# A change to a kernel

A Trainium2 kernel in raw Bass. Each change is traced through the code before it is run; then its result is given, and at the end why.

## The inputs

From the reference program:

~~~python
D_MODEL = 1024
BATCH = 1
SEQ = 256
DEPTH = 2
GRID_W = 64
CTX_LEN = 256
N_MIXERS = 2
N_MOD = 9
D_FF = 2816
GMLP_D_FF = 6 * D_MODEL
GMLP_HALF = GMLP_D_FF // 2
CHUNK = 128
GMLP_GROUPS = 8
HEAD_DIM = 128
N_HEADS = D_MODEL // HEAD_DIM
N_KV_HEADS = 2
Q_DIM = N_HEADS * HEAD_DIM
KV_DIM = N_KV_HEADS * HEAD_DIM
ROPE_THETA = 10000.0
Q_BLOCK = 128
LN_EPS = 1e-5
RMS_EPS = 1e-6
ALPHA = (2.0 * DEPTH) ** 0.25
BETA = (8.0 * DEPTH) ** -0.25
N_A = (DEPTH + 1) // 2
N_B = DEPTH // 2
EPS = 1e-6
NEG_INF = -1e30
HEAD_DIM_2 = 64
ATT_HEADS = 8
ATT_WIDTH = ATT_HEADS * HEAD_DIM_2
MOBA_BLOCK = 256
MOBA_TOPK = 3
MOBA_Q_CHUNK = 32
CONV_WIDTH = 256
CONV_GROUPS = 4
CONV_KERNEL = 31
GLA_HEADS = 4
GLA_DK = 64
GLA_DV = 64
GLA_KWIDTH = GLA_HEADS * GLA_DK
GLA_VWIDTH = GLA_HEADS * GLA_DV
GLA_GATE_RANK = 16
GLA_TAU = 16.0
GLA_CHUNK = 64
MIX_WIDTH = ATT_WIDTH + CONV_WIDTH + GLA_VWIDTH
FFN_RES = 0.5
_drawn_inputs = setup_inputs
def setup_inputs(seed=0):
    out = dict(first_inputs(seed))
    for name, value in second_inputs(seed + 1).items():
        if name != "x":
            out[name + "_2"] = value
    return out
def setup_inputs(seed=0):
    import zlib
    import numpy as np
    out = dict(_drawn_inputs(seed))
    spreads = {}
    factors = {'ctx': 4.063,
     'b_mod': 3.234,
     'gmlp_ln_g': 8.0,
     'gmlp_ln_b': 8.0,
     'gmlp_b_s': 8.0,
     'attn_q_norm': 8.0,
     'attn_k_norm': 8.0,
     'ffn1_norm_2': 5.497,
     'mix_norm_2': 3.299,
     'q_norm_2': 8.0,
     'k_norm_2': 8.0,
     'conv_b_2': 8.0,
     'conv_norm_g_2': 19.009,
     'conv_norm_b_2': 49.742,
     'gla_gate_b_2': 7.935,
     'gla_out_norm_2': 7.383,
     'ffn2_norm_2': 5.323}
    for name, (base, spread) in spreads.items():
        noise = np.random.default_rng([zlib.crc32(name.encode()), seed]).standard_normal(out[name].shape)
        drawn = base * np.exp(spread * noise) if base else spread * noise
        out[name] = __import__('jax').numpy.asarray(drawn.astype(out[name].dtype))
    for name, factor in factors.items():
        out[name] = (out[name] * factor).astype(out[name].dtype)
    return out
~~~

## The kernel

This version passes the check below. Parts that the changes do not touch are left out, as marked.

~~~python
from contextlib import ExitStack
import numpy as np
import concourse.bass as bass
from concourse import mybir
P = 128
B2 = 6
F32 = mybir.dt.float32
F32R = mybir.dt.float32r
I32 = mybir.dt.int32
ALU = mybir.AluOpType
ACT = mybir.ActivationFunctionType
AX = mybir.AxisListType
D = 1024
KD = D // P
T = 256
# ... lines 16 to 24 left out
HEADS, KV_HEADS, HD = 8, 2, 128
QKV = (HEADS + 2 * KV_HEADS) * HD
M_HEADS, M_HD = 8, 64
G_HEADS, G_D = 4, 64
# ... lines 29 to 37 left out
CW = 256
def plan():
    subs = []
    for l in range(DEPTH):
# ... lines 42 to 44 left out
        subs.append(dict(block=1, layer=l, kind="ffn", part=0, streams=both, post=both))
        subs.append(dict(block=1, layer=l, kind=mixer, part=1, streams=both, post=(0,) if last else both))
        subs.append(dict(block=1, layer=l, kind="ffn", part=2, streams=(0,) if last else both,
                         post=(0,) if last else both))
    for l in range(DEPTH):
        for part, kind in enumerate(("ffn", "mix", "ffn")):
            subs.append(dict(block=2, layer=l, kind=kind, part=part, streams=(0,), post=(0,)))
    n = dict(unit=FIRST, inq=FIRST, h=FIRST, sg=0, group=0, pre=0, tr=0, item=0, mix=0)
    for i, s in enumerate(subs):
# ... lines 54 to 81 left out
    return subs
class Items(list):
    def __init__(self, block):
        self.d, self.masked = (HD, False) if block == 1 else (M_HD, True)
        n = HEADS if block == 1 else M_HEADS
        super().__init__((h, t, (t + 1) * P if self.masked else 2 * T) for h in range(n) for t in range(TT))
        self.scale = self.d ** -0.5
class Stages:
    def __init__(self, sem, names):
        self.sem, self.names, self.at = sem, names.split(), 0
# ... lines 92 to 94 left out
    def skip(self, name):
        assert self.names[self.at] == name, (name, self.names[self.at])
        self.at = (self.at + 1) % len(self.names)
    def wait(self, eng, name, turn):
        eng.wait_ge(self.sem, turn * len(self.names) + self.names.index(name) + 1)
class Steps:
    def __init__(self, eng, sem, start=0):
        self.eng, self.sem, self.n, self.loop = eng, sem, start, None
    def value(self, n=None):
        n = self.n if n is None else n
        return n if self.loop is None else n + self.loop[0] * self.loop[1]
# ... lines 106 to 113 left out
    def enter(self, i, each):
        self.loop = (i, each)
        self.first = self.n
    def leave(self, times):
        i, each = self.loop
        assert self.n - self.first == each, (self.n - self.first, each)
        self.n, self.loop = self.first + each * times, None
def program(nc, ins, out, subs):
    u_end = subs[-1]["n_unit"] + dict(ffn=33, gmlp=72, attn=12, mix=16)[subs[-1]["kind"]]
    with ExitStack() as ctx:
        def sb(name, shape, dt=F32):
            return ctx.enter_context(nc.sbuf_tensor(name, shape, dt))
        def sem(name):
            return ctx.enter_context(nc.semaphore(name))
        x = sb("x", [P, 2, TT, D])
# ... lines 129 to 131 left out
        mraw = sb("mraw", [P, 2, 2, D])
        acc = sb("acc", [P, 2, D])
        biasrow = sb("biasrow", [P, D])
        gate = sb("gate", [P, 2, D])
        lnp = sb("lnp", [P, 2, D])
        modc = sb("modc", [P, 2, 3, 2, KD])
        prea = sb("prea", [P, 2, KD])
        gaincol = sb("gaincol", [P, KD])
        cvec = sb("cvec", [P, 3, KD])
        svec = sb("svec", [P, 3, KD])
        sg = sb("sg", [P, 2, 512])
        ht = sb("ht", [P, 2, 512])
        ident = sb("ident", [P, P])
        ones = sb("ones", [P, P])
# ... lines 146 to 159 left out
        cgh_, cgl_ = sb("cgh", [P, KD * 16], F32R), sb("cgl", [P, KD * 16], F32R)
        cgh, cgl = cgh_[:], cgl_[:]
        def alias(*shapes):
            with ExitStack() as a:
                return [a.enter_context(nc.sbuf_tensor(n, s, d)) for n, s, d in shapes]
        xh, xl = alias(("xh", [P, KD, 2 * T], F32R), ("xl", [P, KD, 2 * T], F32R))
        qt_t, kt_t, qeo, sc_t, kvs, sts, cg_t = alias(
            ("qt_t", [64, G_HEADS, T], F32), ("kt_t", [64, G_HEADS, T], F32), ("qeo", [64, 2, G_HEADS, T], F32),
            ("sc_t", [P, TT * G_HEADS, P], F32), ("kvs", [64, G_HEADS, 4, G_D], F32),
            ("sts", [64, G_HEADS, 3, G_D], F32), ("cg_t", [32, T], F32))
        q2, k2, tm2, ch_t, cacc, ctok, cw_t = alias(
            ("q2", [64, M_HEADS, T], F32), ("k2", [64, M_HEADS, T], F32), ("tm2", [P, 2, 1024], F32),
            ("ch_t", [P, 2, T + 32], F32), ("cacc", [P, 2, T], F32), ("ctok", [P, TT, 256], F32),
# ... lines 173 to 178 stand in the diff
                                     ("v1", [P, GM_HALF], F32), ("gb", [P, 2, GM_GROUP], F32))
        v = (v0, v1)
        ql, kvc, _, qt1, kt1, tm1 = alias(("ql", [P, TT, QKV], F32), ("kvc", [P, TT, 2 * KV_HEADS * HD], F32),
                                        ("at_z", [P, TT, D], F32), ("qt1", [P, HEADS, T], F32),
                                        ("kt1", [P, KV_HEADS, 2 * T], F32), ("tm1", [P, 2, 1280], F32))
        proj, om, gg, e1, e2, e3, kt, ke = alias(
            ("proj", [P, TT, 3072], F32), ("om", [P, TT, D], F32), ("gg", [P, TT, 256], F32),
            ("e1", [P, TT, 256], F32), ("e2", [P, TT, 256], F32), ("e3", [P, TT, 256], F32),
            ("kt", [P, TT, 256], F32), ("ke", [P, 2, TT, 256], F32))
        bsrow = mraw[0:1, 0, 0]
        ps = ctx.enter_context(nc.psum_tensor("ps", [P, 8, 512], F32))
# ... lines 190 to 197 left out
        hst = place[:, 1808:1856].rearrange("p (a b) -> p a b", a=8)
        hmv = place[:, 1856:1872].rearrange("p (a b) -> p a b", a=8)
        hrs = place[:, 1872:1880]
        tm_ang = place[:, 1880:1944].rearrange("p (t f) -> p t f", t=TT)
        ang = place[:, 384:512].rearrange("p (a t f) -> p a t f", a=2, t=TT)
        wraw_full = [sem("wraw_full0"), sem("wraw_full1")]
        whi_done, wlo_done = sem("whi_done"), sem("wlo_done")
# ... lines 205 to 210 stand in the diff
        pair_free = sem("pair_free")
        sg_ready, h_ready = sem("sg_ready"), sem("h_ready")
        y_evac = sem("y_evac")
        x_ready, z_ready = sem("x_ready"), sem("z_ready")
        tr_done = sem("tr_done")
        tr_act, tr_dve = sem("tr_act"), sem("tr_dve")
        x_mod = sem("x_mod")
# ... lines 218 to 221 left out
        in_full, ident_ready, svec_ready = sem("in_full"), sem("ident_ready"), sem("svec_ready")
# ... lines 223 to 239 left out
        block = ctx.enter_context(nc.Block())
        def mod_of(s):
            w, b = ("w_mod", "b_mod") if s["block"] == 1 else ("ada_w_2", "ada_b_2")
            return ins[w][s["layer"]].rearrange("(p j) n -> p j n", j=KD), ins[b], 3 * D * s["part"]
        def conds(s):
            return (0, 1)[:len(s["streams"])]
        def ffn_w(s):
            l = s["layer"]
            if s["block"] == 1:
# ... lines 249 to 260 left out
        def after(s):
            return subs[s["i"] + 1] if s["i"] + 1 < len(subs) else None
        def loop(eng, n, per, body, steps=None, each=0):
            turns = n // per
            if turns > 1:
                with eng.Fori(0, turns) as i:
                    if steps:
                        steps.enter(i, each)
                    for j in range(per):
                        body(i * per + j, j, i)
                if steps:
                    steps.leave(turns)
            else:
                for j in range(turns * per):
                    body(j, j, 0)
            for j in range(n - turns * per):
                body(turns * per + j, j, turns)
        def split_steps(n, u0, per):
            return (n - per, per) if u0 + n == u_end else (n, 0)
        @block.sync
        def _(sp):
            unit = [FIRST]
            def load_mod(s, sec, q, mu):
                w, b, off = mod_of(s)
                if q == 0:
                    sp.wait_ge(bias_used, sec + (3 * s["i"] + 1))
                    sp.dma_start(biasrow[0:1, :], b[s["layer"]:s["layer"] + 1, bass.ds(sec * D + off, D)])\
                        .then_inc(bias_full, 16)
                sp.wait_ge(mod_used, mu)
                sp.dma_start(mraw[:, q % 2], w[:, 2 * q:2 * q + 2, bass.ds(sec * D + off, D)])\
                    .then_inc(mraw_full[q % 2], 16)
            def load(u, count, halves, by_column=False):
                slot = u % 2
                sp.wait_ge(wlo_done, count)
                for half, a in enumerate(halves):
                    n_a, n_b = a.shape[1], a.shape[2]
                    if by_column:
                        dst = wraw[:, slot].rearrange("p (a t b) -> p a t b", t=2, b=n_b)[:, :, half]
                    else:
                        dst = wraw[:, slot, half * n_a * n_b:(half + 1) * n_a * n_b]\
                            .rearrange("p (a b) -> p a b", a=n_a)
                    sp.dma_start(dst, a).then_inc(wraw_full[slot], 16)
            def phase(n, per, src, mods=None, by_column=False):
                u0 = unit[0]
                def body(idx, j, i):
                    load(u0 + j, idx + u0, src(idx), by_column)
                    if mods is not None:
                        for sec, q in mods_loaded(per, j, i):
                            load_mod(mods, sec, q, sec * 4 + (12 * mods["i"] + q + 1))
                loop(sp, n, per, body)
# ... lines 311 to 316 stand in the diff
                sp.dma_start(cvec[:, k], v.rearrange("(p j) -> p j", j=KD)).then_inc(in_full, 16)
            sp.dma_start(x[:, 0], ins["x"][0].rearrange("(t p) d -> p t d", p=P)).then_inc(in_full, 16)
# ... lines 319 to 325 stand in the diff
                    w_in, w_out = ffn_w(s)
                    w_in = w_in.rearrange("(k p) (t m c) -> p k t m c", p=P, t=2, c=P)
                    w_out = w_out.rearrange("(m p) n -> p m n", p=P)
                    m0 = 0
                    for g, n in enumerate(GROUPS):
                        phase(n, 2 if g else 4, lambda idx: [
                            w_in[:, :, t, bass.ds(idx + m0, 1), :].rearrange("p k m c -> p k (m c)")
                            for t in range(2)], None if g else nxt, by_column=True)
                        phase(n // 2, 2, lambda idx: [w_out[:, bass.ds(idx * 2 + (m0 + kk), 1), :] for kk in range(2)])
                        m0 += n
                elif s["kind"] == "gmlp":
# ... lines 337 to 339 left out
                    for k, c in enumerate(s["streams"]):
                        phase(12, 4, lambda idx: [w_in[:, kk:kk + 4, bass.ds(idx * CW + GM_HALF, CW)]
                                                  for kk in (0, 4)], nxt if k == 0 else None)
                        if k == 0:
                            sp.wait_ge(mod_used, 12 * (s["i"] + 2) + 2)
                            sp.dma_start(bsrow, ins["gmlp_b_s"].rearrange("a g p -> a (g p)")).then_inc(bs_full, 16)
                        u0 = unit[0]
                        def group(idx, j, i):
                            sp.wait_ge(gb_used, idx + (GM_STEPS * k + 1))
                            for b, a in enumerate((lng, lnb)):
                                row = a[bass.ds(idx * GM_GROUP, GM_GROUP)].partition_broadcast(P)
                                sp.dma_start(gb[:, b], row).then_inc(gb_full, 16)
# ... lines 352 to 357 left out
                        loop(sp, GM_STEPS, 1, group)
                        unit[0] += 6 * GM_STEPS
                    sp.wait_ge(w_used, unit[0])
                elif s["kind"] == "attn":
                    for g, name in enumerate(("attn_q_norm", "attn_k_norm")):
                        sp.dma_start(hgain[:, g], ins[name][0].partition_broadcast(P)).then_inc(att_full, 16)
                    for t in range(TT):
                        sp.dma_start(rope[:, t], ins["rope_1"].rearrange("a (t p) d -> p t a d", p=P)[:, t])\
# ... lines 366 to 371 left out
                elif s["kind"] == "mix":
                    w_in = ins["mix_w_in_2"][s["layer"]].rearrange("(k p) n -> p k n", p=P)
                    w_out = ins["mix_w_out_2"][s["layer"]].rearrange("(m p) n -> p m n", p=P)
                    phase(12, 4, lambda idx: [w_in[:, kk:kk + 4, bass.ds(idx * CW, CW)] for kk in (0, 4)], nxt)
                    phase(4, 2, lambda idx: [w_out[:, bass.ds(idx * 2 + kk, 1), :] for kk in range(2)])
            sp.wait_ge(x_ready, subs[-1]["n_pre"] + len(subs[-1]["streams"]) + 1)
            sp.dma_start(out[0].rearrange("(t p) d -> p t d", p=P), x[:, 0]).then_inc(out_full, 16)
            sp.wait_ge(out_full, 16)
        @block.gpsimd
        def _(pool):
            steps = Steps(pool, pstep)
            steps.link(pool.memset(ident[:], 0.0))
            steps.link(pool.affine_select(out=ident[:], in_=ident[:], compare_op=ALU.not_equal, fill=1.0, base=0,
                                          pattern=[[-1, P]], channel_multiplier=1))
            pool.memset(ones[:], 1.0).then_inc(ident_ready, 1)
# ... lines 387 to 397 left out
            def split_h(n, q0, h0, width, at):
                def body(idx, j, i):
                    pool.wait_ge(pair_free, idx + (q0 + 2))
                    split(bass.ds(idx * width + at, width), (q0 + j) % 2, width)
                loop(pool, n, 2, body, steps, 2)
            for s in subs:
                if s["block"] == 2:
                    pool.wait_ge(gain_used, s["i"] - B2)
                    g = ins[{0: "ffn1_norm_2", 1: "mix_norm_2", 2: "ffn2_norm_2"}[s["part"]]][s["layer"]]
# ... lines 407 to 409 left out
                else:
                    pool.wait_ge(ln_used, s["i"])
                    for k, name in enumerate(("ln_g", "ln_b")):
                        pool.dma_start(lnp[:, k], ins[name][s["layer"], s["part"]].partition_broadcast(P))\
# ... lines 414 to 420 left out
                elif s["kind"] == "gmlp":
                    for k, c in enumerate(s["streams"]):
                        u0, q0 = s["n_unit"] + 36 * k + 12, s["n_inq"] + 24 * k + 12
                        power()
                        def group(idx, j, i):
                            pool.wait_ge(w_used, idx * 6 + u0)
                            for q in range(3):
                                pool.wait_ge(pair_free, idx * 3 + (q0 + q + 2))
                                pool.tensor_tensor(scrap[:], mhalf[:, 0:TT], mhalf[:, 0:TT], ALU.add)
                                split(slice(q * 512, (q + 1) * 512), q % 2, 512)
                        loop(pool, GM_STEPS, 1, group, steps, 3)
                elif s["kind"] == "attn":
                    power(nrm[:].rearrange("p a b -> p (a b)"), TT * 16)
                elif s["kind"] == "mix":
                    turn, l = s["n_mix"], s["layer"]
                    pool.wait_ge(x_ready, s["n_pre"] + 1)
                    loads = [(cg_raw.rearrange("p (k c) -> p k c", k=KD),
# ... lines 438 to 440 left out
                             (out_norm, ins["gla_out_norm_2"][l].partition_broadcast(P)),
                             (hgain[:, 0, 0:M_HD], ins["q_norm_2"][l].partition_broadcast(P)),
                             (hgain[:, 1, 0:M_HD], ins["k_norm_2"][l].partition_broadcast(P)),
                             (conv_norm[:, 0], ins["conv_norm_g_2"][l].partition_broadcast(P)),
                             (conv_norm[:, 1], ins["conv_norm_b_2"][l].partition_broadcast(P))]
                    if turn == 0:
                        loads += [(pos[:], ins["positions_2"][0].rearrange("(t p) -> p t", p=P)),
                                  (freqs, ins["rope_freqs_2"][0].partition_broadcast(P))]
                    with nc.allow_non_contiguous_dma("small tables"):
                        for to, a in loads:
                            pool.dma_start(to, a).then_inc(mix_full, 16)
# ... lines 452 to 468 left out
                if s["block"] == 1:
                    for c in s["post"]:
                        power()
        @block.scalar
        def _(act):
# ... lines 474 to 479 left out
            def phase(n, u0, per, evac=None):
# ... lines 481 to 485 left out
                if u0 + n == u_end:
                    loop(act, n - 1, per, body)
                    body(n - 1, (n - 1) % per, 0, False)
                else:
                    loop(act, n, per, body)
            act.wait_ge(in_full, 5 * 16)
            act.activation(svec[:], cvec[:], ACT.Silu).then_inc(svec_ready, 1)
            act.sem_inc(whi_done, FIRST)
            act.wait_ge(wraw_full[0], 16 * FIRST + 32)
            act.activation(wh[:, 0], wraw[:, 0], ACT.Copy).then_inc(whi_done, 1)
            def prepare_half(s, k, c, source=None):
# ... lines 497 to 499 left out
                for kc in range(4):
                    last = act.activation(ptmp[:, c, kc], ps[:, kc // 2, (kc % 2) * T:(kc % 2 + 1) * T], ACT.Identity,
                                          bias=modc[:, s["i"] % 2, 0, c, kc:kc + 1], scale=prea[:, c, kc:kc + 1])
                last.then_inc(tr_act, 1)
                split_input(r, c)
            def split_input(r, c):
                for half, ready in enumerate((tr_act, tr_dve)):
                    act.wait_ge(ready, r + 1)
                    act.activation(xh[:, 4 * half:4 * half + 4, c * T:(c + 1) * T], ptmp[:, c, 4 * half:4 * half + 4],
                                   ACT.Copy).then_inc(pre_hi, 1)
            def copies(u0, q0, to):
                def evac(idx, j, i):
                    pair = (q0 + j) % 2
                    act.wait_ge(w_used, idx + (u0 + 1))
                    act.activation(to[:, :, bass.ds(idx * CW, CW)], ps[:, 2 * pair:2 * pair + 2, 0:CW], ACT.Copy)\
# ... lines 515 to 528 left out
            for s in subs:
                if s["block"] == 2:
# ... lines 531 to 550 left out
                elif s["kind"] == "gmlp":
                    for k, c in enumerate(s["streams"]):
# ... lines 553 to 572 left out
                        loop(act, GM_STEPS, 1, group)
# ... lines 574 to 584 left out
                elif s["kind"] == "mix":
# ... lines 586 to 598 left out
                    stage("softplus", act.activation(e1[:], e1[:], ACT.Ln, bias=ones[:, 0:1]))
# ... lines 600 to 616 left out
                    copy_output(s["n_tr"] + 1)
                    phase(4, u0 + 12, 2)
        @block.vector
        def _(dve):
            steps = Steps(dve, vstep)
            dve.memset(st[:], 0.0).then_inc(gb_used, 1)
            dve.sem_inc(wlo_done, FIRST + 1)
# ... lines 624 to 632 stand in the diff
                dve.wait_ge(mraw_full[q % 2], sec * 32 + 16 * (n // 2 + q // 2 + 1))
                if q == 0:
                    dve.wait_ge(bias_full, sec * 16 + 16 * (3 * s["i"] + 1))
                else:
                    dve.wait_ge(mod_used, sec * 4 + (n + q + 2))
                for jj in range(2):
                    for c in cs:
                        v = 2 if s["block"] == 2 else c
                        op = dve.scalar_tensor_tensor(out=acc[:, c], in0=mraw[:, q % 2, jj],
                                                      scalar=svec[:, v, 2 * q + jj:2 * q + jj + 1],
                                                      in1=biasrow[:] if q == jj == 0 else acc[:, c],
                                                      op0=ALU.mult, op1=ALU.add)
                    if jj == 1:
                        op.then_inc(mod_used, 1)
                    elif q == 0:
                        op.then_inc(bias_used, 1)
                        dve.wait_ge(bias_used, sec + (3 * s["i"] + 2))
                    else:
                        steps.link(op)
            def mod_end(s, sec):
                dve.wait_ge(cols_ready, sec + (3 * s["i"] + 1))
                nc_ = len(conds(s))
                dst = modc[:, s["i"] % 2, bass.ds(sec, 1), 0:nc_, :].rearrange("p a c k -> p (a c k)")
                dve.tensor_copy(dst, ps[:, 4, 0:nc_ * KD]).then_inc(mcol_done, 1)
# ... lines 657 to 661 left out
            def phase(n, u0, per, evac=None, mods=None, marks=0):
                def body(idx, j, i, split=True):
                    if split:
                        split_next(u0 + idx) if isinstance(idx, int) else split_next(u0 + j, i, per)
                    if mods is not None:
                        for sec, q in mods_taken(per, j, i):
                            mod_unit(mods, sec, q)
                    if evac:
                        evac(idx, j, i)
                    if mods is not None and section_done(per, j, i) is not None:
                        mod_end(mods, section_done(per, j, i))
                each = marks + (3 if mods is not None else 0)
                if u0 + n == u_end:
                    loop(dve, n - 1, per, body, steps, each)
                    body(n - 1, (n - 1) % per, 0, False)
                else:
                    loop(dve, n, per, body, steps, each)
            def factors(s):
                b, nc_ = s["i"] % 2, len(conds(s))
                dve.wait_ge(mcol_done, 3 * s["i"] + 3)
                if s["block"] == 1:
                    op = dve.tensor_scalar(prea[:, 0:nc_], modc[:, b, 1, 0:nc_], 1.0, None, ALU.add)
                else:
                    dve.wait_ge(gain_full, 16 * (s["i"] - B2 + 1))
                    op = dve.scalar_tensor_tensor(out=prea[:, 0], in0=modc[:, b, 1, 0], scalar=1.0, in1=gaincol[:],
                                                  op0=ALU.add, op1=ALU.mult)
                op.then_inc(x_mod, 1)
                dve.wait_ge(x_mod, s["i"] + 1)
                if s["block"] == 2:
                    dve.sem_inc(gain_used, 1)
            def split_input(r, c):
                for half in range(2):
                    dve.wait_ge(pre_hi, 2 * r + 1 + half)
                    at = slice(4 * half, 4 * half + 4)
                    dve.tensor_tensor(xl[:, at, c * T:(c + 1) * T], ptmp[:, c, at],
                                      xh[:, at, c * T:(c + 1) * T].bitcast(F32), ALU.subtract).then_inc(pre_ready, 1)
            def prepare_half(s, k, c):
                r = s["n_tr"] + k
                dve.wait_ge(tr_done, r + 1)
                for kc in range(4, 8):
                    last = dve.tensor_scalar(ptmp[:, c, kc], ps[:, kc // 2, (kc % 2) * T:(kc % 2 + 1) * T],
                                             prea[:, c, kc:kc + 1], modc[:, s["i"] % 2, 0, c, kc:kc + 1],
                                             ALU.mult, ALU.add)
# ... lines 705 to 707 left out
            def gates(s):
                dve.wait_ge(gate_ps, s["i"] + 1)
                for c in range(len(s["post"])):
                    op = dve.tensor_scalar(gate[:, c], ps[:, 4 + 2 * c:6 + 2 * c].rearrange("p a b -> p (a b)"),
                                           0.5 if s["kind"] == "ffn" else 1.0, None, ALU.mult)
                steps.link(op)
            def take_y(s, streams, bank0, u, first):
                dve.wait_ge(w_used, u)
                for k, c in enumerate(streams):
                    for t in range(TT):
                        b = bank0 + 4 * k + 2 * t
                        m = steps.mark(dve.tensor_tensor(z[:, t], ps[:, b:b + 2].rearrange("p a b -> p (a b)"),
                                                         gate[:, c], ALU.mult))
                    for t in range(TT):
                        steps.wait(m - 1 + t)
                        op = dve.scalar_tensor_tensor(out=x[:, c, t], in0=x[:, c, t],
                                                      scalar=ALPHA if first and s["block"] == 1 else 1.0,
                                                      in1=z[:, t], op0=ALU.mult, op1=ALU.add)
                        m2 = steps.mark(op)
                    steps.wait(m2)
                dve.sem_inc(y_evac, 1)
            n_power = [0]
            def layer_norm(s):
                dve.wait_ge(ln_full, 32 * (s["i"] + 1))
                for c in s["post"]:
                    for t in range(TT):
                        for half in range(2):
                            m = steps.mark(dve.bn_stats(st[:, t, half], x[:, c, t, half * 512:(half + 1) * 512]))
# ... lines 736 to 739 left out
                    dve.tensor_scalar(rstd[:], mv[:, :, 1], LN_EPS, None, ALU.add).then_inc(var_ready, 1)
# ... lines 741 to 745 left out
                    for k, op in enumerate((ALU.mult, ALU.add)):
# ... lines 747 to 750 left out
                dve.sem_inc(ln_used, 1)
            def root_mean_square(s):
                dve.wait_ge(ssq_ready, TT * (s["i"] - B2 + 1))
                dve.tensor_scalar(rstd[:], rstd[:], 1.0 / D, RMS_EPS, ALU.mult, ALU.add).then_inc(var_ready, 1)
# ... lines 755 to 759 left out
                dve.sem_inc(z_ready, 1)
            def head_squares(src, nh, d, to, buf):
                steps.link(dve.tensor_tensor(buf[:, 0:nh * d], src, src, ALU.mult))
                return steps.mark(dve.reduce_sum(to, buf[:, 0:nh * d].rearrange("p (h d) -> p h d", h=nh), axis=AX.X))
            def head_factors(d):
                steps.link(dve.tensor_scalar(nrm[:], nrm[:], 1.0 / d, RMS_EPS, ALU.mult, ALU.add))
                dve.sem_inc(var_ready, 1)
# ... lines 767 to 772 left out
            def rotate_heads(a, nh, d, cos, sin, buf):
                half = d // 2
                a = a.rearrange("p (h r d) -> p h r d", h=nh, r=2)
                lo, hi = a[:, :, 0], a[:, :, 1]
                c, s_ = (w.unsqueeze(1).broadcast_to([P, nh, half]) for w in (cos, sin))
# ... lines 778 to 783 left out
                steps.link(dve.tensor_tensor(hi, hi, b[:, 0], ALU.add))
            def softmax_items(n0, items, to):
                def maximum(n):
                    h, t, keys = items[n]
                    dve.wait_ge(s_ps, n0 + n + 1)
                    if items.masked:
                        own = ps[:, n % 2, keys - P:keys]
                        steps.link(dve.tensor_tensor(own, own, causal, ALU.add))
# ... lines 792 to 796 left out
                for n, (h, t, keys) in enumerate(items):
# ... lines 798 to 803 left out
                    dve.tensor_scalar(to[:, t, h * items.d:(h + 1) * items.d], ps[:, 4 + n % 2, 0:items.d],
# ... lines 805 to 811 left out
            def rope_tables():
# ... lines 813 to 818 left out
                steps.link(dve.tensor_scalar(k, a, 1.0 / (2 * np.pi), ROUND, ALU.mult, ALU.add))
                steps.link(dve.tensor_scalar(k, k, ROUND, None, ALU.subtract))
                for i, part in enumerate(TURN):
                    steps.link(dve.scalar_tensor_tensor(out=r, in0=k, scalar=-part, in1=r if i else a,
                                                        op0=ALU.mult, op1=ALU.add))
                steps.link(dve.tensor_scalar(k, r, np.pi / 2, None, ALU.add))
                steps.link(dve.tensor_scalar(a, k, np.pi, -2 * np.pi, ALU.is_gt, ALU.mult))
                steps.link(dve.tensor_tensor(k, k, a, ALU.add))
                steps.link(dve.tensor_scalar(ang, ang, PI_BELOW, -PI_BELOW, ALU.min, ALU.max))
                dve.sem_inc(ang_ready, 1)
# ... lines 829 to 843 stand in the diff
            for s in subs:
                nxt = after(s)
                factors(s)
                if s["block"] == 2:
                    root_mean_square(s)
                for k, c in enumerate(s["streams"]):
                    prepare_half(s, k, c)
# ... lines 851 to 868 left out
                elif s["kind"] == "gmlp":
                    for k, c in enumerate(s["streams"]):
# ... lines 871 to 882 left out
                        dve.tensor_scalar(rstd[:], mv[:, :, 1], LN_EPS, None, ALU.add).then_inc(var_ready, 1)
# ... lines 884 to 886 left out
                        def group(idx, j, i):
# ... lines 888 to 893 left out
                            for b, op in enumerate((ALU.mult, ALU.add)):
# ... lines 895 to 898 left out
                            dve.sem_inc(gb_used, 1)
                            dve.sem_inc(vg_ready, 1)
# ... lines 901 to 910 left out
                        loop(dve, GM_STEPS, 1, group, steps, 6)
# ... lines 912 to 938 left out
                elif s["kind"] == "mix":
# ... lines 940 to 987 left out
                    for n in (1, 2):
                        for h in range(G_HEADS):
                            before = kvs[:, h, 0] if n == 1 else sts[:, h, 1]
                            op = dve.scalar_tensor_tensor(out=sts[:, h, n], in0=before, scalar=decay[:, h * 4 + n:h * 4 + n + 1],
                                                          in1=kvs[:, h, n], op0=ALU.mult, op1=ALU.add)
# ... lines 993 to 1035 left out
                    dve.sem_inc(MV.sem, 1)
# ... lines 1037 to 1047 left out
                    steps.link(dve.tensor_scalar(hrs, hmv[:, :, 1], RMS_EPS, None, ALU.add))
                    dve.sem_inc(var_ready, 1)
# ... lines 1050 to 1053 left out
                    for j, op in enumerate((ALU.mult, ALU.add)):
# ... lines 1055 to 1061 left out
                if s["block"] == 1:
                    layer_norm(s)
                dve.sem_inc(x_ready, len(nxt["streams"]) if nxt else 1)
        @block.tensor
        def _(pe):
            def parts(w_hi, w_lo, x_hi, x_lo):
                return (w_hi, x_hi), (w_lo, x_hi), (w_hi, x_lo)
            def columns(s, sec):
                pe.wait_ge(mod_used, sec * 4 + (12 * s["i"] + 6))
                for c in conds(s):
                    for k in range(KD):
                        m = pe.matmul(ps[:, 4, c * KD + k:c * KD + k + 1], acc[:, c, k * P:(k + 1) * P],
                                      ones[:, 0:1], start=True, stop=True)
                m.then_inc(cols_ready, 1)
            def gate_rows(s):
                pe.wait_ge(mcol_done, 3 * s["i"] + 3)
                pe.wait_ge(y_evac, s["n_group"])
                for c in range(len(s["post"])):
                    for half in range(2):
                        m = pe.matmul(ps[:, 4 + 2 * c + half], ones[:], acc[:, c, half * 512:(half + 1) * 512],
                                      start=True, stop=True)
                m.then_inc(gate_ps, 1)
            def transposes(s):
                for k, c in enumerate(s["streams"]):
                    r = s["n_tr"] + k
                    pe.wait_ge(x_ready, s["n_pre"] + k + 1)
                    if s["block"] == 2:
# ... lines 1089 to 1091 left out
                    src = x[:, c] if s["block"] == 1 else z
                    transpose_stream(src)
            def transpose_stream(src):
                for t in range(TT):
                    for kc in range(KD):
                        off = (kc % 2) * T + t * P
                        m = pe.transpose(ps[:, kc // 2, off:off + P], src[:, t, kc * P:(kc + 1) * P], ident[:])
                m.then_inc(tr_done, 1)
            def features(slot, bank, r, tokens, width):
                for k in range(KD):
                    at = slice(k * CW + r * P, k * CW + (r + 1) * P)
                    for p, (a, b) in enumerate(parts(wh[:, slot, at], wl[:, slot, at], xh[:, k, tokens], xl[:, k, tokens])):
                        m = pe.matmul(ps[:, bank, 0:width], a, b, start=k == p == 0, stop=k == KD - 1 and p == 2)
                return m
            def features_phase(n, u0, q0, width, per, mods=None):
                def body(idx, j, i):
# ... lines 1108 to 1110 left out
                    for r in range(2):
                        m = features(slot, 2 * pair + r, r, slice(0, width), width)
                    m.then_inc(w_used, 1)
                    if mods is not None and section_done(per, j, i) is not None:
                        columns(mods, section_done(per, j, i))
                loop(pe, n, per, body)
            def tokens_phase(n, u0, q0, c, per, mods=None):
                def body(idx, j, i):
# ... lines 1119 to 1121 left out
                    for t in range(TT):
                        at = slice(c * T + t * P, c * T + (t + 1) * P)
                        for k in range(KD):
                            w = slice(k * CW, (k + 1) * CW)
                            for p, (b, a) in enumerate(parts(wh[:, slot, w], wl[:, slot, w], xh[:, k, at], xl[:, k, at])):
                                m = pe.matmul(ps[:, 2 * pair + t, 0:CW], a, b, start=k == p == 0,
                                              stop=k == KD - 1 and p == 2)
                    m.then_inc(w_used, 1)
                    if mods is not None and section_done(per, j, i) is not None:
                        columns(mods, section_done(per, j, i))
                loop(pe, n, per, body)
            def out_unit(u, count, width, bank0, chunk0, ready, start=False, stop=False, halves=None):
# ... lines 1134 to 1136 left out
                for t in range(width // P):
                    for kk in range(2):
                        at = slice((chunk0 + kk) * width + t * P, (chunk0 + kk) * width + (t + 1) * P)
                        x_hi, x_lo = halves(chunk0 + kk, t) if halves else (hh[:, at], hl[:, at])
                        for half in range(2):
                            w = slice(kk * D + half * 512, kk * D + (half + 1) * 512)
                            for p, (b, a) in enumerate(parts(wh[:, slot, w], wl[:, slot, w], x_hi, x_lo)):
                                m = pe.matmul(ps[:, bank0 + 2 * t + half], a, b, start=start and kk == p == 0,
                                              stop=stop and kk == 1 and p == 2, skip_group_check=not start and not stop)
                m.then_inc(w_used, 1)
            def add_zero(banks, start):
                for b in banks:
                    for at in range(0, 512, P):
                        m = pe.matmul(ps[:, b, at:at + P], zeros[:], zeros[:], start=start and at == 0, stop=not start,
                                      skip_group_check=True)
# ... lines 1152 to 1157 left out
            def attention(n0, items, q, k, v):
# ... lines 1159 to 1166 left out
                for n, (h, t, keys) in enumerate(items):
# ... lines 1168 to 1170 left out
                    for a in range(0, keys, P):
                        m = pe.transpose(ps[:, 2 + n % 2, a:a + P], sg[:, n % 2, a:a + P], ident[:])
# ... lines 1173 to 1178 left out
                    for c in range(keys // P):
                        m = pe.matmul(ps[:, 4 + n % 2, 0:items.d], ht[:, n % 2, c * P:(c + 1) * P], v(h, c),
                                      start=c == 0, stop=c == keys // P - 1)
                    m.then_inc(o_ps, 1)
            pe.wait_ge(ident_ready, 2)
            pe.wait_ge(ws_full, 16)
            for g in range(SG_GROUPS):
                m = pe.transpose(ps[:, g // 4, (g % 4) * P:(g % 4 + 1) * P],
# ... lines 1187 to 1194 stand in the diff
                gate_rows(s)
                transposes(s)
                pe.wait_ge(pre_ready, 2 * (s["n_tr"] + len(s["streams"])))
                if s["kind"] == "ffn":
                    W = T * len(s["streams"])
                    both = W == 2 * T
                    m0, u0 = 0, s["n_unit"]
                    for g, n in enumerate(GROUPS):
# ... lines 1203 to 1207 left out
                        if g == 0 and nxt:
                            pe.wait_ge(mcol_done, 3 * s["i"] + 6)
# ... lines 1210 to 1213 left out
                elif s["kind"] == "gmlp":
                    for k, c in enumerate(s["streams"]):
# ... lines 1216 to 1220 left out
                        if k == 0 and nxt:
                            pe.wait_ge(mcol_done, 3 * s["i"] + 6)
                        add_zero(range(4, 8), True)
                        def group(idx, j, i):
                            for q in range(3):
# ... lines 1226 to 1230 left out
                                for r in range(2):
                                    features(slot, 2 * pair + r, r, slice(c * T, (c + 1) * T), T)
                                for r in range(2):
                                    m = 2 * q + r
                                    g = idx * 2 + m // 3
                                    for t in range(TT):
                                        to = ps[:, 2 * pair + r, T + t * P:T + (t + 1) * P]
                                        pe.matmul(to, vg[:, t, m * P:(m + 1) * P],
                                                  wst[:, bass.ds(g, 1), :].rearrange("p a b -> p (a b)"),
                                                  start=True, stop=False)
                                        last = pe.matmul(to, ones[0:1, :], bsrow[:, bass.ds(g * P, P)],
# ... lines 1242 to 1246 left out
                        loop(pe, GM_STEPS, 1, group)
                        add_zero(range(4, 8), False).then_inc(y_closed, 1)
                elif s["kind"] == "attn":
# ... lines 1250 to 1254 left out
                    for n in range(HEADS * TT):
                        h, t = divmod(n, TT)
                        pe.transpose(ps[:, n // 4, (n % 4) * P:(n % 4 + 1) * P], ql[:, t, h * HD:(h + 1) * HD], ident[:])
                    for h in range(KV_HEADS):
                        for t in range(2 * TT):
                            src = kvc[:, t] if t < TT else ql[:, t - TT, HEADS * HD:]
                            m = pe.transpose(ps[:, 4 + h, t * P:(t + 1) * P], src[:, h * HD:(h + 1) * HD], ident[:])
# ... lines 1262 to 1264 left out
                    def values(h, c):
                        at = (h // (HEADS // KV_HEADS) + KV_HEADS) * HD
                        src = kvc[:, c] if c < TT else ql[:, c - TT, HEADS * HD:]
                        return src[:, at:at + HD]
# ... lines 1269 to 1274 left out
                elif s["kind"] == "mix":
# ... lines 1276 to 1278 left out
                    for t in range(TT):
                        at = slice(t * P, (t + 1) * P)
                        for k in range(KD):
                            w = slice(k * 16, (k + 1) * 16)
                            for p, (b, a) in enumerate(parts(cgh[:, w], cgl[:, w], xh[:, k, at], xl[:, k, at])):
                                m = pe.matmul(ps[:, 5, t * 16:(t + 1) * 16], a, b, start=k == p == 0,
                                              stop=k == KD - 1 and p == 2)
                    MP.done("cg", m)
                    MV.wait(pe, "cgt", turn)
                    for t in range(TT):
                        m = pe.transpose(ps[0:16, 6, t * P:(t + 1) * P], cg_tok[:, t * 16:(t + 1) * 16], ident[:])
# ... lines 1290 to 1296 left out
                    for t in range(TT):
                        for bank, mask in ((5, tri), (6, suf)):
                            pe.matmul(ps[:, bank, t * T:(t + 1) * T], mask, gg[:, t], start=True, stop=True)
                        for h in range(G_HEADS):
                            at = (h * TT + t) * 2
                            m = pe.matmul(ps[0:64, 7, at:at + 2], gg[:, t, h * G_D:(h + 1) * G_D], tri[:, 63:P:64],
# ... lines 1303 to 1305 left out
                    for bank, src in ((0, e1), (2, kt)):
                        for h in range(G_HEADS):
                            for t in range(TT):
                                at = (h % 2) * T + t * P
                                m = pe.transpose(ps[0:64, bank + h // 2, at:at + P], src[:, t, h * G_D:(h + 1) * G_D], ident[:])
# ... lines 1311 to 1313 left out
                    for t in range(TT):
                        for h in range(G_HEADS):
# ... lines 1316 to 1318 left out
                            for j in range(2):
                                at = (h % 2) * T + (2 * t + j) * G_D
                                m = pe.matmul(ps[0:64, 6 + h // 2, at:at + G_D], ke[:, j, t, h * G_D:(h + 1) * G_D], cv,
# ... lines 1322 to 1324 left out
                    for t in range(TT):
                        for h in range(G_HEADS):
                            to = ps[:, t, h * G_D:(h + 1) * G_D]
                            pe.matmul(to, sc_t[:, t * G_HEADS + h], proj[:, t, 2560 + h * G_D:2560 + (h + 1) * G_D],
                                      start=True, stop=False)
                            for j in range(0 if t else 1, 2):
                                n = 2 * t + j
                                state = kvs[:, h, 0] if n == 1 else sts[:, h, n - 1]
                                m = pe.matmul(to, qeo[:, j, h, t * P:(t + 1) * P], state, start=False, stop=j == 1)
                    MP.done("o", m)
                    MV.wait(pe, "shaped", turn)
                    for g in range(2):
                        for h in range(M_HEADS):
                            for t in range(TT):
                                at = (h % 2) * T + t * P
                                src = proj[:, t, g * 512 + h * M_HD:g * 512 + (h + 1) * M_HD]
                                m = pe.transpose(ps[0:64, 4 * g + h // 2, at:at + P], src, ident[:])
# ... lines 1342 to 1386 left out
~~~

## The check

Each version is built for the chip and then run in the instruction-level simulator with its race detector on. The run must end, and the outputs must be finite and agree with the reference within bounds. A version can fail by a data race, a semaphore race, a deadlock, NaN or inf, wrong values, a read of memory that it has not written, or a refusal by the build. The simulator fills memory that was never written with NaN and refuses most reads of bytes that still belong to an earlier tile. The race detector takes semaphore waits and drains, with what follows from them, as order. Queue order serves between TensorE's matmuls and transposes, except in the row-tile case below; on another engine it does not order a compute instruction's write after an earlier compute instruction's read, whatever the distance. It also counts as data races, when nothing orders them, two engines on one PSUM bank and 32-partition quadrant, reads included; two matmuls from different row tiles of one tiling mode into one bank and quadrant; and two Pool instructions in which different Q7 cores both read or both write the same 16 partitions, the cores being counted from each operand's start partition. A wait on an engine's compute instruction covers its earlier compute instructions. Most reads of SBUF or PSUM bytes last written under another tensor's name are refused, padding included.

## Change 1, to the kernel above

~~~diff
--- before.py
+++ after.py
@@ -173,6 +173,7 @@
             ("cw_t", [P, 2, 32], F32))
         sb("place_of_inputs", [P, 2 * KD * 2 * T])
         hh, hl = alias(("hh", [P, 12 * 512], F32R), ("hl", [P, 12 * 512], F32R))
+        first_w, = alias(("first_w", [P, 6, 2, D], F32))
         ptmp, z = alias(("ptmp", [P, 2, KD, T], F32), ("z", [P, TT, D], F32))
         _, v0, vg, _, v1, gb = alias(("gm_hh", [P, 1536], F32), ("v0", [P, GM_HALF], F32),
                                      ("vg", [P, TT, GM_GROUP], F32), ("gm_hl", [P, 1536], F32),
@@ -205,6 +206,8 @@
         w_used = sem("w_used")
         mraw_full = [sem("mraw_full0"), sem("mraw_full1")]
         mod_used = sem("mod_used")
+        first_full = [sem("first_full%d" % i) for i in range(6)]
+        first_used, first_bias, first_rows = sem("first_used"), sem("first_bias"), sem("first_rows")
         bias_full, bias_used = sem("bias_full"), sem("bias_used")
         cols_ready, mcol_done = sem("cols_ready"), sem("mcol_done")
         gate_ps = sem("gate_ps")
@@ -311,6 +314,9 @@
                 unit[0] += n
             for full in wraw_full:
                 sp.sem_inc(full, 16 * FIRST)
+            for full in mraw_full:
+                sp.sem_inc(full, 64)
+            sp.sem_inc(bias_full, 32)
             for k, name in enumerate(("c", "c_ctx", "c_2")):
                 v = ins[name]
                 v = v.rearrange("a n -> (a n)") if len(v.shape) == 2 else v
@@ -319,7 +325,16 @@
             sp.dma_start(x[:, 1], ins["ctx"][0].rearrange("(t p) d -> p t d", p=P)).then_inc(in_full, 16)
             sp.dma_start(ht[:].rearrange("p a b -> p (a b)").rearrange("p (g q) -> p g q", g=SG_GROUPS),
                          ins["gmlp_w_s"][0].rearrange("g p q -> p g q")).then_inc(ws_full, 16)
-            loop(sp, 12, 4, lambda idx, j, i: load_mod(subs[0], i, j, idx + 1))
+            w, b, off = mod_of(subs[0])
+            sp.dma_start(gate[0:2].rearrange("p a b -> p (a b)"), b[subs[0]["layer"], off:off + 2 * D].partition_broadcast(2))\
+                .then_inc(first_bias, 16)
+            for n in range(8):
+                if n % 2 == 0:
+                    load_mod(subs[0], 2, n // 2, n // 2 + 9)
+                if n >= 6:
+                    sp.wait_ge(first_used, n - 5)
+                at = off + n // 4 * D
+                sp.dma_start(first_w[:, n % 6], w[:, 2 * (n % 4):2 * (n % 4) + 2, at:at + D]).then_inc(first_full[n % 6], 16)
             for s in subs:
                 nxt = after(s)
                 if s["kind"] == "ffn":
@@ -624,9 +639,9 @@
             dve.sem_inc(pair_free, FIRST + 1)
             dve.sem_inc(h_ready, FIRST + 1)
             dve.sem_inc(w_used, FIRST)
-            dve.sem_inc(mod_used, 2)
+            dve.sem_inc(mod_used, 2 + 8)
             steps.link(dve.memset(biasrow[:], 0.0))
-            dve.sem_inc(bias_used, 1)
+            dve.sem_inc(bias_used, 1 + 2)
             def mod_unit(s, sec, q):
                 cs = conds(s)
                 n = 12 * s["i"]
@@ -829,15 +844,24 @@
                 dve.wait_ge(rope2_ready, 1)
             dve.wait_ge(in_full, 5 * 16)
             dve.wait_ge(svec_ready, 1)
-            def first_mods(idx, j, i):
-                mod_unit(subs[0], i, j)
-                if j == 3:
-                    mod_end(subs[0], i)
-            loop(dve, 12, 4, first_mods, steps, 3)
+            for q in range(4):
+                mod_unit(subs[0], 2, q)
             for half in range(2):
                 dve.wait_ge(wst_ps, half + 1)
                 dve.tensor_copy(wst[:, 4 * half:4 * half + 4].rearrange("p a b -> p (a b)"), ps[:, half])\
                     .then_inc(wst_ready, 1)
+            nc_ = len(conds(subs[0]))
+            for sec in range(2):
+                dve.wait_ge(first_used, 4 * (sec + 1))
+                dve.wait_ge(first_bias, 16)
+                dve.tensor_tensor(gate[0:nc_, sec], ps[0:nc_, 4 + 2 * sec:6 + 2 * sec].rearrange("p a b -> p (a b)"),
+                                  gate[0:nc_, sec], ALU.add).then_inc(first_rows, 1)
+            for sec in range(2):
+                dve.wait_ge(cols_ready, sec + 1)
+                dve.tensor_copy(modc[:, 0, sec, 0:nc_], ps[:, 2 + sec, 0:nc_ * KD].rearrange("p (k c) -> p c k", c=nc_))\
+                    .then_inc(mcol_done, 1)
+            dve.sem_inc(cols_ready, 1)
+            dve.sem_inc(mcol_done, 1)
             dve.sem_inc(x_ready, len(subs[0]["streams"]))
             dve.wait_ge(whi_done, FIRST + 1)
             dve.tensor_tensor(wl[:, 0], wraw[:, 0], wh[:, 0].bitcast(F32), ALU.subtract).then_inc(wlo_done, 1)
@@ -1187,8 +1211,25 @@
                                  ht[:, g // 4, (g % 4) * P:(g % 4 + 1) * P], ident[:])
                 if g % 4 == 3:
                     m.then_inc(wst_ps, 1)
-            for sec in range(3):
-                columns(subs[0], sec)
+            pe.wait_ge(svec_ready, 1)
+            cs = slice(2, 3) if subs[0]["block"] == 2 else slice(0, 2)
+            nc_ = len(conds(subs[0]))
+            for n in range(8):
+                sec, q = divmod(n, 4)
+                pe.wait_ge(first_full[n % 6], 16 * (n // 6 + 1))
+                for half in range(2):
+                    for jj in range(2):
+                        m = pe.matmul(ps[0:nc_, 4 + 2 * sec + half], svec[:, cs, 2 * q + jj],
+                                      first_w[:, n % 6, jj, half * 512:(half + 1) * 512],
+                                      start=q == jj == 0, stop=q == 3 and jj == 1)
+                m.then_inc(first_used, 1)
+            for sec in range(2):
+                pe.wait_ge(first_rows, sec + 1)
+                for kc in range(KD):
+                    m = pe.transpose(ps[:, 2 + sec, nc_ * kc:nc_ * (kc + 1)], gate[0:nc_, sec, kc * P:(kc + 1) * P],
+                                     ident[0:nc_, 0:nc_])
+                m.then_inc(cols_ready, 1)
+            pe.wait_ge(mod_used, 14)
             pe.wait_ge(wst_ready, 2)
             for s in subs:
                 nxt = after(s)
~~~

### Trace

1. Hunks in order.
   - `first_w` is a new alias, [P, 6, 2, D] F32, placed beside `hh`/`hl`.
   - Semaphores `first_full[0..5]`, `first_used`, `first_bias` and `first_rows` are new.
   - SP adds 64 to each `mraw_full` and 32 to `bias_full`.
   - SP replaces twelve `load_mod` calls by four for section 2. It adds a DMA into `gate[0:2]` and eight DMAs into `first_w`.
   - DVE presets `mod_used` to 10 and `bias_used` to 3.
   - DVE runs `mod_unit` for section 2 only. After the `wst` copies it adds the bias into `gate` from banks 4-7, then copies banks 2 and 3 to `modc`.
   - PE replaces three `columns` calls by 32 matmuls into banks 4-7 and 16 transposes into banks 2 and 3.

2. Space and overlap. `first_w` takes 6*2*1024*4 = 49152 bytes; `hh` plus `hl` take 2*12*512*4 = 49152. The footprint is equal, so nothing grows. The bytes are shared with `ptmp`, `z`, `hh`, `v0` and others. Can one of those be written while PE still reads `first_w`? The ACT and DVE writes of `ptmp` come after a `tr_done` wait (DVE: `dve.wait_ge(tr_done, r + 1)`). `tr_done` is incremented by a PE transpose issued after all 32 matmuls, and matmuls complete in program order. ACT's own wait is among the left-out lines, but its source is those transposes' PSUM. The other aliases belong to later work. Each slot of `first_w` is filled under its own name before its read. Closed.

3. Preset counts, section 2, sub 0 (i=0, n=0).
   - `load_mod` q=0 waits for `bias_used` 2+1 = 3; the preset is 1+2 = 3, issued after the linked `biasrow` memset.
   - Its `mu` is n//2+9, giving 9, 10, 11, 12. The old idx+1 for section 2 gave 9 to 12.
   - With `mod_used` at 10, q=0 and q=1 go at once. q=2 needs 11, which is unit 0 finished with slot 0; q=3 needs 12.
   - `mod_unit` waits for `mraw_full[q % 2]` at 64+16*(q//2+1), so 80 then 96. The preset 64 plus one or two DMAs meets it, and the second DMA of a slot is issued only after the first was consumed.
   - `bias_full` needs 48 = 32+16.
   - `bias_used` after q=0, jj=0 needs 2+2 = 4 = 3+1.
   - q=1 waits for `mod_used` 11, q=3 for 13; the final value is 14.
   - The next sub's first load asks for 13 and `bias_used` 4. Both hold once section 2 has released slot 0 and `biasrow`.
   
   The counts close.

4. Slots of `first_w`. n=0..5 fill slots 0..5 on separate semaphores. n=6 waits for `first_used` 1 and refills slot 0; n=7 waits for 2 and refills slot 1. PE waits for `first_full[n % 6]` at 16*(n//6+1): 16 for n=0..5, then 32 for n=6 and 7. `first_used` sits on the last of the four matmuls of a unit, so the release covers them all. No early fill of a shared count is possible.

5. Can the startup cycle? SP at n=6 needs `mod_used` 12 and then `first_used` 1. DVE reaches `mod_unit` after `in_full` and `svec_ready`, whose DMAs SP issued earlier. PE needs `ident_ready`, `ws_full`, `svec_ready` and `first_full[0]`. None of these needs a later SP item. DVE then waits for `wst_ps`, which PE raises before the new matmuls. PE waits for `first_rows` only after `first_used` 8, and DVE gives it after 4 and 8. `pe.wait_ge(mod_used, 14)` comes from units that DVE runs before any of that. Acyclic.

6. The matmuls. The stationary operand `svec[:, cs, 2 * q + jj]` is [P, 2], stepping KD along the partition. The moving operand is [P, 512] F32, and the output `ps[0:2, 4 + 2*sec + half]` is one full bank. Both `c` and `w` use "(p j)", so partition p and index j name the same row on both sides. Start is at q=jj=0 once per bank, stop at q=3, jj=1. With half as the outer loop two groups are open together, but in different banks, so the zero region described in the Trainium skill's PSUM page does not cross them. Sub 0 is block 1, so rows 0 and 1 are `c` and `c_ctx`, matching `svec[:, v]` with v=c.

7. Bias and bank conflicts. `gate[0:2]` receives 2048 bias values, sections 0 and 1, on both partitions. DVE waits for `first_bias` 16, reads one PSUM and one SBUF input, and writes SBUF in place. While it reads banks 4 and 5 after `first_used` 4, PE may write 6 and 7. While it reads 6 and 7, PE may transpose into bank 2. While it copies bank 2 after `cols_ready` 1, PE may write bank 3. While it copies `wst` from 0 and 1, PE is in 4-7. No bank is shared at any of these moments.

8. Transposes: input [2, 128], identity [2, 2], output [128, 2] at columns 2kc and 2kc+1, all F32 from partition 0. Every one uses the same row group, so no row-tile conflict arises. The DVE view "p (k c) -> p c k" with c=2 reads column 2k+c into `modc[:, 0, sec, c, k]`, the old layout. Is section 2 of `modc` missed? Printed readers use sections 0 and 1 (`prea` and the bias). The gate goes through `acc` in `gate_rows`, and `acc` holds section 2 last, as before. Closed.

9. Hand-over to the main loop. `cols_ready` is 2 from PE plus 1 from DVE, added after DVE waited for 2. Sub 1 then waits for 4, one further PE increment. `mcol_done` is two copy completions plus a bare increment; the increment may run ahead of a copy. Does any wait get fooled? `gate_rows` and `factors` ask for 3, which needs both copies whatever the order. No printed line waits for 1 or 2.
   - `gate_rows` overwrites banks 4-7 after that 3, with DVE's reads finished before `first_rows` 2.
   - `transposes` overwrites banks 0-3 after `wst_ready` 2 and `mcol_done` 3.
   - `acc` is read after `mod_used` 14.
   - `gates` overwrites `gate` after `gate_ps`, which follows the PE transposes that read it.

10. Step counts on DVE. The old loop linked 3 per turn over three turns; the straight code links 3 in all, and `Steps` counts outside a loop through `n`. No `loop` check is involved.

11. Weighing. The riskiest new access is the later reuse of `first_w`'s bytes by `ptmp`; on DVE it is closed by `dve.wait_ge(tr_done, r + 1)`. Next is the mixed counting of `mcol_done`, closed by waits that need the full 3. Arithmetic, layout and presets agree, and no fault was met. Remaining risk lies in left-out early users of the shared bytes and in builder treatment of the 2-row transpose. The forecast is a pass.

Verdict before the run: it passes the check (chance of passing: 83 in 100).

### Result

The version passed the check.

## Why change 1 passed

A near version failed with a semaphore race:

~~~text
SemaphoreRace: PE (I-10305) increments semaphore 118:cols_ready from 2 to 3 and is not ordered after DVE (I-6015)'s wait for it >= 1, which can be met by PE (I-10227) (incremented it to 1) and also by this update: on hardware the wait may pass after either.
~~~

From that version to this one (the hunks that bear on the fault; 2 others are left out):

~~~diff
--- before.py
+++ after.py
@@ -851,7 +851,15 @@
                 dve.tensor_copy(wst[:, 4 * half:4 * half + 4].rearrange("p a b -> p (a b)"), ps[:, half])\
                     .then_inc(wst_ready, 1)
+            nc_ = len(conds(subs[0]))
+            for sec in range(2):
+                dve.wait_ge(first_used, 4 * (sec + 1))
+                dve.wait_ge(first_bias, 16)
+                dve.tensor_tensor(gate[0:nc_, sec], ps[0:nc_, 4 + 2 * sec:6 + 2 * sec].rearrange("p a b -> p (a b)"),
+                                  gate[0:nc_, sec], ALU.add).then_inc(first_rows, 1)
             for sec in range(2):
                 dve.wait_ge(cols_ready, sec + 1)
-                dve.tensor_copy(modc[:, 0, sec].rearrange("p c k -> p (c k)"), ps[:, 4 + sec, 0:2 * KD]).then_inc(mcol_done, 1)
+                dve.tensor_copy(modc[:, 0, sec, 0:nc_], ps[:, 2 + sec, 0:nc_ * KD].rearrange("p (k c) -> p c k", c=nc_))\
+                    .then_inc(mcol_done, 1)
+            dve.sem_inc(cols_ready, 1)
             dve.sem_inc(mcol_done, 1)
             dve.sem_inc(x_ready, len(subs[0]["streams"]))
@@ -1205,24 +1213,21 @@
                     m.then_inc(wst_ps, 1)
             pe.wait_ge(svec_ready, 1)
-            vs = slice(2, 3) if subs[0]["block"] == 2 else slice(0, 2)
+            cs = slice(2, 3) if subs[0]["block"] == 2 else slice(0, 2)
+            nc_ = len(conds(subs[0]))
             for n in range(8):
                 sec, q = divmod(n, 4)
                 pe.wait_ge(first_full[n % 6], 16 * (n // 6 + 1))
+                for half in range(2):
+                    for jj in range(2):
+                        m = pe.matmul(ps[0:nc_, 4 + 2 * sec + half], svec[:, cs, 2 * q + jj],
+                                      first_w[:, n % 6, jj, half * 512:(half + 1) * 512],
+                                      start=q == jj == 0, stop=q == 3 and jj == 1)
+                m.then_inc(first_used, 1)
+            for sec in range(2):
+                pe.wait_ge(first_rows, sec + 1)
                 for kc in range(KD):
-                    to = ps[:, 4 + sec, kc:kc + KD + 1:KD] if subs[0]["block"] == 1 else ps[:, 4 + sec, kc:kc + 1]
-                    for jj in range(2):
-                        m = pe.matmul(to, first_w[:, n % 6, jj, kc * P:(kc + 1) * P], svec[:, vs, 2 * q + jj],
-                                      start=q == jj == 0, stop=False, skip_group_check=True)
-                m.then_inc(first_used, 1)
-                if q == 3:
-                    pe.wait_ge(first_bias, 16)
-                    for kc in range(KD):
-                        to = ps[:, 4 + sec, kc:kc + KD + 1:KD] if subs[0]["block"] == 1 else ps[:, 4 + sec, kc:kc + 1]
-                        at = sec * D + kc * P
-                        m = pe.matmul(to, gate[0:1].rearrange("p a b -> p (a b)")[:, at:at + P],
-                                      ones[0:1, 0:2 if subs[0]["block"] == 1 else 1], start=False, stop=True,
-                                      skip_group_check=True)
-                    m.then_inc(cols_ready, 1)
-            pe.sem_inc(cols_ready, 1)
+                    m = pe.transpose(ps[:, 2 + sec, nc_ * kc:nc_ * (kc + 1)], gate[0:nc_, sec, kc * P:(kc + 1) * P],
+                                     ident[0:nc_, 0:nc_])
+                m.then_inc(cols_ready, 1)
             pe.wait_ge(mod_used, 14)
             pe.wait_ge(wst_ready, 2)
~~~

The place most easily broken is `cols_ready`. It must reach 3 before the next sub, whose first `mod_end` waits for 4, yet PE now makes only two real increments, one on the last transpose of each section. The missing third is `dve.sem_inc(cols_ready, 1)`, issued on DVE after that engine's own `dve.wait_ge(cols_ready, sec + 1)` for 1 and for 2. It therefore cannot be what meets either wait.

The near version raised the third count on PE with `pe.sem_inc(cols_ready, 1)`, which is I-10305: the message gives "from 2 to 3", and PE's two increments on matmuls come before it. Nothing ordered it after DVE's wait for 1, nor after the increment of I-10227 that this wait counted. The message says the wait can be met by I-10227 "and also by this update". The Trainium skill's PSUM page gives the mechanism: a sequencer instruction waits only for dispatch of earlier work, so its increment can fire while a matmul is still in flight. The rule behind the message: an increment that a wait did not count, but that could also meet it, must be ordered after the wait or after the increments that the wait counted.

PE's two remaining increments sit on transposes, which complete in program order, so the first is what meets the wait for 1. The bare `dve.sem_inc(mcol_done, 1)` may run ahead of a copy, but the printed waits start at 3, which needs all three.

On a chip. No chip run of this version is shown, and a pass in the simulator leaves that open.

The trace in hindsight. The forecast was right. Step 9 decided it: "added after DVE waited for 2" is the order the near version lacked, although step 9 does not say what a PE increment would have done and step 11 ranks reuse of `first_w` as riskiest.

Step 7, "While it copies `wst` from 0 and 1, PE is in 4-7", is false for the first copy: it may start at `wst_ps` 1, when PE may still be transposing into bank 1. The banks differ, so the conclusion stands.

Step 2 rests on left-out lines for ACT's wait and for "The other aliases belong to later work". The result settles, for the simulator, that doubt and the builder's treatment of the 2-row transpose.

To carry over. When a startup path replaces a semaphore's increments and tops up the count with a bare one, check which engine issues it and that, for every wait for a lower value, it is ordered after that wait or after the increments that the wait counts. The engine that does the waiting is a safe place when its waits come first.
